# A change to a kernel

A Trainium2 kernel in raw Bass. Each change is traced through the code before it is run; then its result is given, and at the end why.

## The inputs

From the reference program:

~~~python
D_MODEL = 1024
BATCH = 1
SEQ = 1024
DEPTH = 2
DEC_BATCH = 8
DEC_SEQ = 8
PAST_LEN = 512
PAGE_SIZE = 128
N_EVEN = (DEPTH + 1) // 2
N_ODD = DEPTH // 2
N_HEADS = 8
HEAD_DIM = 64
N_KV_HEADS = 2
KV_GROUP = N_HEADS // N_KV_HEADS
D_ATTN = N_HEADS * HEAD_DIM
D_KV = N_KV_HEADS * HEAD_DIM
N_IDX_HEADS = 8
D_IDX = 64
TOPK_MAX = 256
Q_BLOCK = 128
ROPE_THETA = 10000.0
POOL_WINDOWS = (2, 4, 8, 16)
N_POOL_GROUPS = 4
D_POOL = D_MODEL // 2
D_POOL_GROUP = D_POOL // N_POOL_GROUPS
POOL_BUF = 15
D_IN_EVEN = D_ATTN + 2 * D_KV + N_IDX_HEADS * D_IDX + D_IDX + N_IDX_HEADS + D_POOL
D_OUT_EVEN = D_ATTN + D_POOL
D_SGU = D_MODEL
N_SGU_HEADS = 8
D_SGU_HEAD = D_SGU // N_SGU_HEADS
CHUNK = 128
D_FF = -(-8 * D_MODEL // (3 * 256)) * 256
EPS = 1e-6
kernel_name = 'hybrid_dsa_pool_gmlp_decode_step'
_drawn_inputs = setup_inputs
def setup_inputs(seed: int = 0) -> dict:
    key = jax.random.key(seed)
    ks = jax.random.split(key, 32)
    f32 = jnp.float32
    n_pages = PAST_LEN // PAGE_SIZE
    n_pool = (DEC_BATCH * n_pages * 5) // 4
    def nrm(k, shape, scale=1.0):
        return scale * jax.random.normal(k, shape, f32)
    def gain(k, shape):
        return 1.0 + 0.05 * jax.random.normal(k, shape, f32)
    page_table = jax.random.permutation(ks[6], n_pool)[:DEC_BATCH * n_pages].reshape(DEC_BATCH, n_pages).astype(jnp.int32)
    return {
        'x_prompt': nrm(ks[0], (BATCH, SEQ, D_MODEL)),
        'x_sample': nrm(ks[1], (DEC_BATCH, DEC_SEQ, D_MODEL)),
        'cache_k': nrm(ks[2], (N_EVEN, n_pool, PAGE_SIZE, N_KV_HEADS, HEAD_DIM)),
        'cache_v': nrm(ks[3], (N_EVEN, n_pool, PAGE_SIZE, N_KV_HEADS, HEAD_DIM)),
        'cache_idx_k': nrm(ks[4], (N_EVEN, n_pool, PAGE_SIZE, D_IDX)),
        'state_pool': nrm(ks[5], (N_EVEN, DEC_BATCH, POOL_BUF, D_POOL)),
        'page_table': page_table,
        'norm_mix_pre': gain(ks[7], (DEPTH, D_MODEL)),
        'norm_mix_post': gain(ks[8], (DEPTH, D_MODEL)),
        'norm_ffn_pre': gain(ks[9], (DEPTH, D_MODEL)),
        'norm_ffn_post': gain(ks[10], (DEPTH, D_MODEL)),
        'w_in_even': nrm(ks[11], (N_EVEN, D_MODEL, D_IN_EVEN), D_MODEL ** -0.5),
        'w_out_even': nrm(ks[12], (N_EVEN, D_OUT_EVEN, D_MODEL), D_OUT_EVEN ** -0.5),
        'w_pool_group': nrm(ks[13], (N_EVEN, N_POOL_GROUPS, D_POOL_GROUP, D_POOL_GROUP), D_POOL_GROUP ** -0.5),
        'pool_scale': gain(ks[14], (N_EVEN, D_POOL)),
        'w_in_odd': nrm(ks[15], (N_ODD, D_MODEL, 2 * D_SGU), D_MODEL ** -0.5),
        'sgu_norm_g': gain(ks[16], (N_ODD, D_SGU)),
        'sgu_norm_b': nrm(ks[17], (N_ODD, D_SGU), 0.02),
        'w_spatial': nrm(ks[18], (N_ODD, N_SGU_HEADS, CHUNK, CHUNK), CHUNK ** -0.5),
        'b_spatial': gain(ks[19], (N_ODD, N_SGU_HEADS, CHUNK)),
        'w_out_odd': nrm(ks[20], (N_ODD, D_SGU, D_MODEL), D_SGU ** -0.5),
        'w_ffn_gate_up': nrm(ks[21], (DEPTH, D_MODEL, 2 * D_FF), D_MODEL ** -0.5),
        'w_ffn_down': nrm(ks[22], (DEPTH, D_FF, D_MODEL), D_FF ** -0.5),
    }
def setup_inputs(seed=0):
    import zlib
    import numpy as np
    out = dict(_drawn_inputs(seed))
    spreads = {}
    factors = {'sgu_norm_b': 2.881}
    for name, (base, spread) in spreads.items():
        noise = np.random.default_rng([zlib.crc32(name.encode()), seed]).standard_normal(out[name].shape)
        drawn = base * np.exp(spread * noise) if base else spread * noise
        out[name] = __import__('jax').numpy.asarray(drawn.astype(out[name].dtype))
    for name, factor in factors.items():
        out[name] = (out[name] * factor).astype(out[name].dtype)
    return out
~~~

## The kernel

This version passes the check below. Parts that the changes do not touch are left out, as marked.

~~~python
from contextlib import ExitStack
import numpy as np
import concourse.bass as bass
from concourse import mybir
F32 = mybir.dt.float32
F32R = mybir.dt.float32r
BF16 = mybir.dt.bfloat16
I32 = mybir.dt.int32
ALU = mybir.AluOpType
ACT = mybir.ActivationFunctionType
AX = mybir.AxisListType
ds = bass.ds
P = 128
D = 1024
NB = D // P
SEQ = 1024
# ... lines 17 to 47 left out
def constants():
# ... lines 49 to 72 left out
    pos = np.concatenate([np.arange(SEQ), PAST + r % DT]).astype(np.float32)
# ... lines 74 to 77 left out
class Phase:
# ... lines 79 to 82 left out
    def chunk(self, i, p):
        return self.c0 + 2 * i + (p ^ self.off)
    def slot(self, local):
        return (local + self.off) % 2
def phases():
# ... lines 88 to 104 left out
    for ph in out:
        ph.c0, ph.win = chunk, list(win)
        ph.base = {k: v for k, v in freed.items()}
        ph.prev = [(prev.free[p], freed[prev.free[p], p]) if prev else None for p in (0, 1)]
        ph.hb = FH * gus + 1
        gus += ph.name == "gu"
        ph.off = chunk % 2
# ... lines 112 to 116 left out
        ph.end = {k: v for k, v in freed.items()}
# ... lines 118 to 129 left out
def build_kernel(nc, ins, outs):
# ... lines 131 to 134 left out
    with ExitStack() as ctx:
# ... lines 136 to 151 left out
        WL, _ = place("w_lo", [P, 2, FH * P], F32R)
        KT, kt_at = place("keys_t", [P, SEQ + NS], F32)
        IKT, ikt_at = place("idx_keys_t", [P, SEQ + NS], F32)
# ... lines 155 to 207 left out
        IKS = [over("idx_keys_split0", [P, 2, 512], F32R, h_at, 7552), over("idx_keys_split1", [P, 2, SEQ], F32R, a_at, 0)]
# ... lines 209 to 212 left out
        R = [over("relu_short", [P, 2, 512], F32, h_at, 10624), over("relu", [P, 2, SEQ], F32, y_at, 0)]
# ... lines 214 to 218 left out
        KS = [over("keys_split0", [P, 2, 2, SEQ], F32R, h_at, 0), over("keys_split1", [P, 2, 2, SEQ], F32R, x_at, 0)]
# ... lines 220 to 222 left out
        MK = [over("mask_even", [P, SEQ], BF16, h_at, 9216), over("mask_odd", [P, SEQ], BF16, h_at, 9728)]
        MK_LONG = over("mask_even_long", [P, SEQ], BF16, x_at, 4096)
        QR = over("queries_tile", [P, 4, P], F32, tt_at, 0)
        PR_SHORT = over("probs_short", [P, RING, 512], F32, y_at, 0)
        PR_LONG = [over("probs_long_a", [P, 4, SEQ], F32, h_at, 0), over("probs_long_b", [P, 4, SEQ], F32, y_at, 0)]
# ... lines 228 to 261 left out
        def S(name):
            if name not in sems:
                sems[name] = ctx.enter_context(nc.semaphore(name))
            return sems[name]
# ... lines 266 to 389 left out
        X_AT = {9: (0,), 10: (1, 2), 11: (3, 4), 12: (5, "sample", 6)}
# ... lines 391 to 399 left out
        def _(sp):
# ... lines 401 to 404 left out
            def load_chunk(ph, i, p):
                c = ph.chunk(i, p)
                if not (isinstance(c, int) and c < 2):
                    sp.wait_ge(S("w_lo"), c - 1)
# ... lines 409 to 469 left out
            def in_stage(g):
# ... lines 471 to 473 left out
                def spill_queries(j):
                    sp.wait_ge(S("rope_out"), 10 * g + 7 + j)
# ... lines 476 to 495 left out
                for local in range(2, 15):
# ... lines 497 to 507 left out
                    if local == 4 and g == 0:
                        sp.wait_ge(S("xt_ps"), 8)
# ... lines 510 to 536 left out
            def first_queries(g):
                if g == 0:
                    sp.wait_ge(S("rope_out"), 20)
# ... lines 540 to 547 left out
            def attend(g):
# ... lines 549 to 551 left out
                else:
                    sp.wait_ge(S("w_used"), phase("gu", 0, 0, 1).c0 + 2 * FH)
# ... lines 554 to 587 left out
            def spatial_weights(g):
                if g:
                    sp.wait_ge(S("w_used"), phase("dn", 0, 1, 1).c0 + 8)
                else:
                    sp.wait_ge(S("x0_out"), 32)
                    sp.wait_ge(S("a_lo"), 8 * a_at_(0, 1) + 8)
# ... lines 594 to 615 left out
            sp.wait_ge(S("rope_out"), 10)
            sp.dma_start(RP[:], ins["rope"][:, :, 512:SEQ + NS]).then_inc(S("rope_in"), 16)
# ... lines 618 to 624 left out
            def gated(g):
# ... lines 626 to 647 left out
                sp.wait_ge(S("a_lo"), 8 * a_at_(0, "gate") + 8)
# ... lines 649 to 696 left out
            sp.wait_ge(S("w_used"), phase("gu", 0, 1, 1).c0 + 2 * FH)
# ... lines 698 to 714 left out
        def _(pe):
            def chunk(ph, i, p, x_hi, x_lo, ready=None, passed=None, order=None):
                c = ph.chunk(i, p)
                g = ph.g
                pe.wait_ge(S("w_lo"), c + 1)
# ... lines 720 to 741 left out
            def a_lo(k):
# ... lines 743 to 751 left out
            def first_pair(ph, split, m=None, pre=None, root_at=None):
                g = ph.g
                for p in (0, 1):
                    pe.wait_ge(S("w_lo"), ph.c0 + p + 1)
# ... lines 756 to 759 left out
                def products(k, p, parts):
                    at = slice(P * k, P * k + P)
                    for w, x in parts:
                        for b, lo, hi in halves(g):
                            mm = pe.matmul(PS[:, 2 * p + b, 0:hi - lo], w[:, p, at], x(k)[:, lo:hi],
                                           start=(k == 0 and w is WH and x is a_hi),
                                           stop=(k == ph.kt - 1 and x is a_lo))
# ... lines 767 to 781 left out
                first, second = ((WH, a_hi), (WL, a_hi)), ((WH, a_lo),)
                for k in range(ph.kt - 2):
# ... lines 784 to 787 left out
                    pe.wait_ge(S("a_lo"), 8 * split + k + 1)
                    for p in (0, 1):
                        products(k, p, second)
                for p in (0, 1):
                    for k in (ph.kt - 2, ph.kt - 1):
# ... lines 793 to 797 left out
                        if p == 0:
                            squares(k)
                            pe.wait_ge(S("a_lo"), 8 * split + k + 1)
                        mm = products(k, p, second)
                    mm.then_inc(S("w_used"), 1)
            def out_linear(ph, between):
                for local in range(8):
# ... lines 805 to 810 left out
                    chunk(ph, local // 2, local % 2, a_hi, a_lo, ready, order=order)
            def linear(ph, split=None, m=None, pre=None, root_at=None, after=None):
                if split is None:
                    chunk(ph, 0, 0, a_hi, a_lo)
                    chunk(ph, 0, 1, a_hi, a_lo)
# ... lines 816 to 819 left out
                with pe.Fori(1, ph.iters) as i:
                    chunk(ph, i, 0, a_hi, a_lo)
                    chunk(ph, i, 1, a_hi, a_lo)
            def gate_up(ph, between=None):
                x_hi, x_lo = (a_hi, a_lo) if ph.g or ph.layer == 0 else (b_hi, b_lo)
                first = 0
                if between:
                    first = GU_PAIRS[ph.g]
                    pe.wait_ge(S("a_lo"), 8 * a_at_(ph.g, 2 * ph.layer) + 8)
# ... lines 829 to 888 left out
            def load_x():
                pe.wait_ge(S("x_in"), 64)
                for n in range(NB):
# ... lines 892 to 895 left out
                    mm.then_inc(S("xt_ps"), 1)
                    if n == 1:
                        pe.wait_ge(S("g_in"), 16 * 7)
                        pe.transpose(PS[:, 6, 0:84], GN[:], IDENT[0:84, 0:84]).then_inc(S("setup_pe"), 1)
                block_sums(0, 0)
                spread(0, 0)
                pe.wait_ge(S("xt_cp"), 8)
            def next_block(i):
                n = X_BLOCKS[i]
                if i == 0:
                    pe.wait_ge(S("x_in"), 144)
                if i >= 2:
                    pe.wait_ge(S("xt_cp"), 8 + i - 1)
                for k in range(4):
                    mm = pe.transpose(PS[:, 1 + 2 * (i % 2), P * k:P * k + P], XN[:, k, P * n:P * n + P], IDENT)
                mm.then_inc(S("xt_ps"), 1)
            def next_sample():
                for n in range(NB):
# ... lines 914 to 920 stand in the diff
                    next_sums()
                if k == 7:
                    pe.wait_ge(S("rope_out"), 9)
                    spread(1, 1)
            def next_sums():
                pe.wait_ge(S("ss_p"), 14)
                pe.wait_ge(S("ss_s"), 2)
                for k, lo, w in tiles(1):
                    mm = pe.matmul(PS[0:w, 7, 2 * k:2 * k + 1], SS[:, lo:lo + w], ONES[:, 0:1], start=True, stop=True)
                mm.then_inc(S("n_sum"), 1)
            def rows_of(src, rows, bank, g, idn, first=0):
                for k, lo, w in tiles(g):
                    at = bank * 512 + P * k + first
                    mm = pe.transpose(PSF[0:w, at:at + rows], src[:, lo:lo + w], idn)
                mm.then_inc(S("nat"), 1)
            def in_stage(g):
                ph = phase("in", g)
                c0, off = 512 * g, ph.off
                own, other = 4 + 2 * off, 6 - 2 * off
                def pooled(pg):
# ... lines 941 to 948 left out
                    if pg == 3:
                        pe.wait_ge(S("rope_out"), 10 * g + 3)
# ... lines 951 to 953 left out
                def opening():
                    LATE = 3
                    def block(local, k):
                        p = ph.slot(local)
                        if k == 0:
                            pe.wait_ge(S("w_lo"), ph.c0 + local + 1)
# ... lines 960 to 962 left out
                        for w, x in ((WH, a_hi), (WH, a_lo), (WL, a_hi)):
# ... lines 964 to 968 left out
                    if g:
                        pe.wait_ge(S("ik_lo"), 1)
                        pe.wait_ge(S("rope_out"), 10)
                        first_scores(0)
                        first_scores(1)
                    for k in range(NB + LATE):
                        if k < NB:
                            pe.wait_ge(S("a_lo"), 8 * g + k + 1)
# ... lines 977 to 985 left out
                for local in range(2, 15):
                    chunk(ph, local // 2, ph.slot(local), a_hi, a_lo,
                          None if g else {13: last_block, 14: next_scale}.get(local))
                    if local == 2:
                        pe.wait_ge(S("rope_out"), 10 * g + 1)
                        rows_of(KT[:, c0:c0 + T[g]], P, own, g, IDENT)
                    if local == 3:
                        pe.wait_ge(S("rope_out"), 10 * g + 2)
                        rows_of(IKT[0:HD, c0:c0 + T[g]], HD, other, g, IDENT[0:HD, 0:HD])
# ... lines 995 to 1006 left out
                    if g == 0:
                        for i in X_AT.get(local, ()):
                            if i == "sample":
                                next_sample()
                            else:
                                next_block(i)
# ... lines 1013 to 1022 left out
            def scores(g, u, t, h):
# ... lines 1024 to 1028 left out
                for part in range(2):
                    for b in range(k):
                        mm = pe.matmul(PS[:, idx_bank(g, h) + b, 0:w], IQS[g][:, u % 2, h, :], IKS[g][:, part, b * w:b * w + w],
# ... lines 1032 to 1035 left out
            def index():
                pe.wait_ge(S("ik_lo"), 2)
                pe.wait_ge(S("rope_out"), 20)
# ... lines 1039 to 1048 left out
            def related_new():
                pe.wait_ge(S("iqz"), 2)
                for b in range(DB):
                    mm = pe.matmul(PS[0:NS, 2, NS * b:NS * b + NS], IQZ[:, b, :], IKT[:, SEQ:SEQ + NS], start=True, stop=True)
# ... lines 1053 to 1131 left out
            def attend_sample():
# ... lines 1133 to 1159 left out
                for b in range(DB + 2):
                    if b + 1 < DB:
                        turn(b + 1)
                    if b < DB:
# ... lines 1164 to 1168 left out
                        for bank, lo, hi, keys in ((2 * x, 0, PAST, KTB[:, x, :]), (2 * x + 1, PAST, KCOL, KT[:, SEQ:SEQ + NS])):
# ... lines 1170 to 1185 left out
            def gate(g):
                ph = phase("u", g)
                x_hi, x_lo = (a_hi, a_lo) if g else (b_hi, b_lo)
# ... lines 1189 to 1235 left out
            def gate_values(g, between):
                ph = phase("v", g)
                x_hi, x_lo = (a_hi, a_lo) if g else (b_hi, b_lo)
                for local in range(8):
                    def ready(k):
                        if local == 0:
                            pe.wait_ge(S("a_hi"), 8 * a_at_(g, 1) + k + 1)
                            pe.wait_ge(S("a_lo"), 8 * a_at_(g, 1) + k + 1)
# ... lines 1244 to 1246 left out
            def gated_out(ph, split, between):
                x_hi, x_lo = (a_hi, a_lo) if ph.g else (b_hi, b_lo)
                for local in range(8):
                    def ready(k):
                        if local == 0:
                            pe.wait_ge(S("a_hi"), 8 * split + k + 1)
                            pe.wait_ge(S("a_lo"), 8 * split + k + 1)
# ... lines 1254 to 1372 left out
        def _(act):
            def hi_part(ph, i, p):
                wait(act, S(f"w_in{p}"), ph.win[p] + 16 * ph.nd * (i + 1))
                n = ph.kt * P
                act.activation(WH[:, p, 0:n], WR[:, p, 0:n], ACT.Copy).then_inc(S("w_hi"), 1)
            def loop(ph, take, early=False, unrolled=0, aside=None):
                def body(i, last, made=False):
                    for p in (0, 1):
                        wait(act, S("w_used"), ph.c0 + 2 * i + p + 1)
# ... lines 1382 to 1416 left out
            def hidden_block(g, s, n):
# ... lines 1418 to 1421 left out
                if (g, s) == (1, 0) and n >= 2:
                    act.wait_ge(S("a_lo"), 8 * a_at_(g, s) + n - 1)
# ... lines 1424 to 1427 left out
            def keep_root(g, s):
                act.wait_ge(S("n_b"), spread_at("pre", g, s) + 1)
                act.activation(RB[g][:, 0:T[g]], PSF[:, 2048:2048 + T[g]], ACT.Copy).then_inc(S("rb"), 1)
            def split(a, n, g):
                act.wait_ge(S("a_t"), 8 * (a if a < 2 else 2 + g) + n + 1)
                act.activation(AR[:, 0, n, 0:T[g]], TT[:, n % 2, 0:T[g]], ACT.Copy).then_inc(S("a_hi"), 1)
            def load_x():
                for n in range(NB):
                    act.wait_ge(S("xt_ps"), n + 1)
# ... lines 1437 to 1439 left out
                    act.activation(X[:, n, 0:512], src, ACT.Copy).then_inc(S("xt_cp"), 1)
                root(0, 0)
                act.wait_ge(S("setup_pe"), 1)
                act.activation(GC[:], PS[:, 6, 0:84], ACT.Copy).then_inc(S("setup_a"), 1)
# ... lines 1444 to 1450 left out
            def next_sample():
                act.wait_ge(S("xt_cp"), 15)
                act.wait_ge(S("pool_out0"), 16)
                act.activation(SQS[:], Y[:, :, 512:T[1]], ACT.Square).then_inc(S("ss_s"), 1)
            def index_queries(g, u):
                k = IDX_T[g][u - IDX_U[g][0]] - 4 * g
                if u > 1:
                    act.wait_ge(S("idx_mm"), 8 * (u - 1))
                for half in range(2):
                    r = slice(64 * half, 64 * half + 64)
                    act.activation(IQS[g][r, u % 2, 4 * half:4 * half + 4, :], IQ[r, :, P * k:P * k + P], ACT.Copy).then_inc(S("iq_hi"), 1)
            def in_stage(g):
# ... lines 1463 to 1471 left out
                def swap_halves(local, r, p):
# ... lines 1473 to 1475 left out
                    else:
                        wait(act, S("rope_out"), r - 1)
                    for q in range(2 if local == 1 else 4):
                        o = 32 * (q ^ 1)
                        ins_ = act.activation(aux(p, g)[o:o + 32], hv(SQ[32 * q:32 * q + 32, p, 0:T[g]], g), ACT.Copy)
                    ins_.then_inc(S("rope_sw"), 1)
                def rows(dst, width, value, bank, t0):
                    act.wait_ge(S("nat"), value)
                    for lo, hi, w in ((0, 4, P), (4, 5, NS)):
                        if lo < NT[g]:
                            src = PSF[0:w, 512 * bank + P * lo:512 * bank + P * hi].rearrange("p (k d) -> p k d", d=P)
                            ins_ = act.activation(dst[0:w, t0 + lo:t0 + hi, :], src[:, :, 0:width], ACT.Copy)
                    ins_.then_inc(S("nat_a"), 1)
                for local in range(15):
                    p = ph.slot(local)
                    act.wait_ge(S("w_used"), ph.c0 + local + 1)
# ... lines 1492 to 1496 left out
                    elif g:
                        act.activation(IKS[1][:, 0, :], IKT[:, 0:SEQ], ACT.Copy).then_inc(S("ik_hi"), 1)
                        index_queries(1, IDX_U[1][0])
                    else:
                        hi_part(ph.next, 0, p)
                    if 2 <= local < 6:
                        pg = local - 2
                        act.wait_ge(S("halo"), g + 1)
                        if g == 0:
                            act.activation(XPE[:, pg, BUF:BUF + 512], PS[:, 2 * p, :], ACT.Copy).then_inc(free, 1)
                        else:
                            act.activation(XPE[:, pg, BUF:BUF + 288], PS[:, 2 * p, 0:288], ACT.Copy)
                            act.activation(XPE[:, pg, BUF + 288:BUF + 512], PS[:, 2 * p + 1, 0:224], ACT.Copy)
                            dst = XPE[:, pg, BUF + 512:EXT].rearrange("p (b r) -> p b r", b=DB)[:, :, BUF:]
                            act.activation(dst, PS[:, 2 * p + 1, 224:288].rearrange("p (b t) -> p b t", b=DB), ACT.Copy).then_inc(free, 1)
                    else:
# ... lines 1513 to 1519 left out
                        act.activation(hv(SQ[:, p, 0:T[g]], g), lin(p, g), ACT.Copy,
# ... lines 1521 to 1527 left out
                    if local == 2:
                        if g:
                            act.wait_ge(S("kv_out"), 16 * 12)
                        rows(KN, P, 4 * g + 1, 4 + 2 * off, 0)
                    if local == 3:
                        rows(IKN, HD, 4 * g + 3, 6 - 2 * off, 0)
                    if local == 4:
                        pooled_hi(0)
                    if local == 5:
                        pooled_hi(1)
                    if g == 0:
                        for i in X_AT.get(local, ()):
                            if i == "sample":
                                next_sample()
                            else:
# ... lines 1543 to 1560 stand in the diff
                act.wait_ge(S("idx_mm"), 8 * u + h + 1)
                wait(act, S("s_acc"), 8 * u + h - 1)
                act.activation(R[g][:, h % 2, 0:m].rearrange("p (c n) -> p c n", c=k),
                               PS[:, idx_bank(g, h):idx_bank(g, h) + k, 0:m // k],
                               ACT.Relu, scale=HD ** -0.5).then_inc(S("idx_r"), 1)
            def second_opening():
                act.wait_ge(S("w_used"), phase("in", 0).c0 + 15)
                split(1, 0, 1)
                for k in range(NB):
                    relus(0, k // 4, IDX_T[0][k // 4], 2 * k % 8)
                    relus(0, k // 4, IDX_T[0][k // 4], 2 * k % 8 + 1)
                    if k < NB - 1:
                        split(1, k + 1, 1)
            def index():
                act.wait_ge(S("pool_out2"), 32)
                for u, t in zip(IDX_U[1], IDX_T[1]):
                    for h in range(8):
                        relus(1, u, t, h)
                        index_sample(8 * (u - 2) + h)
                        if h == 1 and u < IDX_U[1][-1]:
                            index_queries(1, u + 1)
# ... lines 1582 to 1586 left out
            def sample_queries(first):
# ... lines 1588 to 1590 left out
                for j in (first, first + 1):
                    act.activation(dst[0:64, 0, j], src[0:64, j], ACT.Copy)
                    ins_ = act.activation(dst[64:128, 1, j], src[64:128, j], ACT.Copy)
                ins_.then_inc(S("iqz"), 1)
            def index_sample(q):
                b, step = divmod(q, 4)
                if step == 0:
                    act.wait_ge(S("ikt_ps"), b + 1)
                    wait(act, S("rel_mm"), b if b > 1 else 0)
                    act.activation(IKTB[b % 2][:], PS[:, 0, :], ACT.Copy).then_inc(S("ikt_cp"), 1)
# ... lines 1601 to 1609 left out
            def keys(g, kv):
                n = 512 * (g + 1)
                for r in range(2):
                    act.activation(KS[g][64 * r:64 * r + 64, kv, 0, 0:n], KT[64 * kv:64 * kv + 64, 0:n], ACT.Copy).then_inc(S("ks_hi"), 1)
# ... lines 1614 to 1620 left out
            def split_keys(g):
                if g:
                    act.wait_ge(S("w_used"), phase("dn", 0, 0, 1).c0 + 8)
# ... lines 1624 to 1627 left out
                act.activation(VS[:, 0, 0:4 * (g + 1), :], VN[:, 0:4 * (g + 1), :], ACT.Copy).then_inc(S("ks_hi"), 1)
            def queries(t, half):
# ... lines 1630 to 1633 left out
                act.activation(QST[t // 4][r, 4 * half:4 * half + 4, :], QR[r, :, :], ACT.Copy).then_inc(S("qst_hi"), 1)
            def heads_of_sample(j):
# ... lines 1636 to 1640 left out
                act.activation(dst[0:64, 0, j], src[0:64, j], ACT.Copy)
                ins_ = act.activation(dst[64:128, 1, j], src[64:128, j], ACT.Copy)
                if j == 3:
                    ins_.then_inc(S("qz"), 1)
            def attend(g):
# ... lines 1646 to 1659 left out
                for kind, t, z, kk in items(g):
# ... lines 1661 to 1670 left out
                    elif kind == "tr":
# ... lines 1672 to 1674 left out
                        act.activation(PT[:, kc % 2, 0, :], PS[:, 4 + kc % 2, :], ACT.Copy).then_inc(S("pt_hi"), 1)
# ... lines 1676 to 1679 left out
                    elif kind == "o":
                        act.wait_ge(S("pv_mm"), kbase(t, z) + t + 1)
                        at = slice(P * (t - 4 * g), P * (t - 4 * g) + P)
                        act.activation(AR[64 * z:64 * z + 64, 0, 0:4, at],
                                       PS[64 * z:64 * z + 64, 6 + z, :].rearrange("p (j q) -> p j q", j=4), ACT.Copy).then_inc(S("o_hi"), 1)
            def attend_sample():
                def page_keys(b):
                    act.wait_ge(S("kt_ps"), b + 1)
                    wait(act, S("qks_mm"), b - 1)
                    act.activation(KTB[:, b % 2, :], PS[:, 4 + b % 2, :], ACT.Copy).then_inc(S("ktb"), 1)
                def turned(b):
                    act.wait_ge(S("ps_tr"), b + 1)
                    wait(act, S("pvs_mm"), b - 1)
                    act.activation(PTS[:, b % 2, 0:NS * NPG], PS[:, 6, 0:NS * NPG], ACT.Copy)
                    act.activation(PTS[0:NS, b % 2, NS * NPG:NS * NPG + NS], PS[0:NS, 6, NS * NPG:NS * NPG + NS], ACT.Copy).then_inc(S("pts"), 1)
# ... lines 1695 to 1706 left out
                for half in range(2):
                    r = slice(64 * half, 64 * half + 64)
                    for j in range(4):
                        ins_ = act.activation(AR[r, 0, j, 512:T[1]].rearrange("p (b t) -> p b t", b=DB),
                                              PS[r, 7, :].rearrange("p (b h t) -> p h b t", b=DB, h=8)[:, 4 * half + j], ACT.Copy)
                ins_.then_inc(S("o_hi"), 1)
            def out_like(ph, mp, aside=None):
                g = ph.g
                def take(i, p):
# ... lines 1716 to 1718 left out
                    act.activation(hv(flat(Y[:, ds(n, 1), 0:T[g]]), g), lin(p, g), ACT.Copy).then_inc(S(f"free_a{p}"), 1)
                loop(ph, take, unrolled=ph.iters if aside else 0, aside=aside)
            def gate_up(ph, early=False, aside=None):
                g = ph.g
                def take(i, p):
# ... lines 1724 to 1726 left out
                    else:
                        wait(act, S("free_d1"), ph.base["d", 1] + i + 1)
                        act.activation(flat(HR[:, 0, ds(i, 1), 0:T[g]]), TT[:, 1, 0:T[g]], ACT.Copy).then_inc(S("h_hi"), 1)
                warm(ACT.Silu)
                loop(ph, take, early, GU_PAIRS[g] if aside else 0, aside)
            def down(ph, mp, aside=None):
                g = ph.g
                def first(i, p):
                    act.activation(hv(flat(Y[:, ds(2 * i + p, 1), 0:T[g]]), g), lin(p, g), ACT.Copy).then_inc(S(f"free_a{p}"), 1)
# ... lines 1736 to 1748 left out
                if ph.half == 0 and (g, ph.layer) in ((1, 0), (0, 1)):
                    act.wait_ge(S("a_lo"), 8 * a_at_(*((0, 2) if g else (1, 1))) + 8)
# ... lines 1751 to 1758 left out
            def post(g, s):
# ... lines 1760 to 1778 left out
                act.wait_ge(S("w_used"), nxt.c0 + 1)
                hi_part(nxt, 1, 0)
                keep_root(g, s)
                if g and s == 2:
                    for k, _, w in tiles(1):
                        bank = ROW_BANK[k % 2]
                        act.wait_ge(S("y_ps"), 8 + k + 1)
                        act.activation(XR[0:w, k, :], PSF[0:w, 512 * bank:512 * bank + D], ACT.Copy).then_inc(S("y_cp"), 1)
            def gate(g):
                ph = phase("v", g)
                def aside(c):
# ... lines 1790 to 1795 left out
                    for n in V_AT.get(c, ()):
# ... lines 1797 to 1801 left out
                for local in range(8):
# ... lines 1803 to 1807 left out
                    act.wait_ge(S("w_used"), ph.c0 + local + 1)
# ... lines 1809 to 1816 left out
                act.activation(WMT[:].rearrange("p g s -> p (g s)"), PSF[:, 2048:3072], ACT.Copy)
                act.activation(WM8T[:].rearrange("p g s -> p (g s)"), PS[0:NS, 6, :], ACT.Copy).then_inc(S("wmt"), 1)
                ph = phase("u", g)
                def rows(k):
                    w = tiles(g)[k][2]
                    act.wait_ge(S("vr_ps"), NT[0] * g + k + 1)
                    act.activation(ZN[0:w, k, :], PSF[0:w, 2048 + 1024 * (k % 2):3072 + 1024 * (k % 2)], ACT.Copy,
# ... lines 1824 to 1838 left out
                def gated_hi(n):
# ... lines 1840 to 1842 left out
                    act.activation(AG[:, 0, n, 0:T[g]], U[:, n, 0:T[g]], ACT.Copy).then_inc(S("a_hi"), 1)
                rows(0)
                for local in range(8):
                    p = local % 2
                    act.wait_ge(S("w_used"), ph.c0 + local + 1)
# ... lines 1848 to 1876 left out
            for pg in range(4):
                act.activation(XPE[:, pg, BUF + 512:EXT].rearrange("p (b r) -> p b r", b=DB)[:, :, 0:BUF],
                               PS[:, 7, P * pg:P * pg + DB * BUF].rearrange("p (b r) -> p b r", b=DB), ACT.Copy).then_inc(S("setup_a"), 1)
# ... lines 1880 to 1949 left out
        def _(pool):
            def lo_part(ph, i, p):
                wait(pool, S("w_hi"), ph.chunk(i, p) + 1)
                n = ph.kt * P
                pool.tensor_tensor(WL[:, p, 0:n], WR[:, p, 0:n], WH[:, p, 0:n].bitcast(F32), ALU.subtract).then_inc(S("w_lo"), 1)
# ... lines 1955 to 1969 left out
            def gated_loop(ph, aside=None):
                g = ph.g
                low_here = low_by_pool(ph)
                def turn(i, nxt, j):
# ... lines 1974 to 1983 left out
                    if low_here:
                        wait(pool, S("h_hi"), ph.hb + i)
                        pool.tensor_tensor(flat(HR[:, 1, ds(i, 1), 0:T[g]]), TT[:, 1, 0:T[g]],
                                           flat(HR[:, 0, ds(i, 1), 0:T[g]].bitcast(F32)), ALU.subtract).then_inc(S("h_lo"), 1)
# ... lines 1988 to 1994 left out
            def split(a, n, g):
                pool.wait_ge(S("a_hi"), 8 * a + n + 1)
                pool.tensor_tensor(AR[:, 1, n, 0:T[g]], TT[:, n % 2, 0:T[g]], AR[:, 0, n, 0:T[g]].bitcast(F32), ALU.subtract).then_inc(S("a_lo"), 1)
            def resid_lo(g, s, n, z):
# ... lines 1999 to 2001 left out
                pool.tensor_tensor(AO[:, 1, n, 0:T[g]], z, AO[:, 0, n, 0:T[g]].bitcast(F32), ALU.subtract).then_inc(S("a_lo"), 1)
# ... lines 2003 to 2005 left out
            def values_aside(c):
                for n in V_AT.get(c, ()):
                    resid_lo(1, 0, n, z_home(1, 0, n))
            def channel_aside(g, s):
                at = GU_AT[1 - g]
                def aside(c):
                    for n in range(NB):
                        if at[n] + GU_LAG == c:
                            resid_lo(g, s, n, z_home(g, s, n))
                return aside
            def in_stage(g):
                ph = phase("in", g)
                pool.wait_ge(S("rope_in"), 16 * (g + 1))
                for local in range(14):
                    p = ph.slot(local)
                    if local < 13:
# ... lines 2022 to 2027 stand in the diff
                        wait(pool, S("rope_out"), r - 1)
                        pool.tensor_tensor(TT[:, p, 0:T[g]], SQ[:, p, 0:T[g]], RP[:, 0, 0:T[g]], ALU.mult).then_inc(S("rope_t2"), 1)
            def index_queries_lo(g, u):
                t = IDX_T[g][u - IDX_U[g][0]]
                at = slice(P * (t - 4 * g), P * (t - 4 * g) + P)
                for half in range(2):
                    r, o = slice(64 * half, 64 * half + 64), slice(64 - 64 * half, 128 - 64 * half)
                    pool.wait_ge(S("iq_hi"), 2 * u + half + 1)
                    pool.tensor_tensor(IQS[g][o, u % 2, 4 * half:4 * half + 4, :], IQ[r, :, at],
                                       IQS[g][r, u % 2, 4 * half:4 * half + 4, :].bitcast(F32), ALU.subtract).then_inc(S("iq_lo"), 1)
                    pool.wait_ge(S("iq_lo"), 2 * u + half + 1)
# ... lines 2039 to 2052 stand in the diff
                pool.wait_ge(S("w_lo"), ph.c0 + 16)
                for u in IDX_U[1]:
                    index_queries_lo(1, u)
                queries(0, 0)
                queries(0, 1)
            def split_keys(g):
                pool.wait_ge(S("ks_hi"), 5 * g + 5)
                pool.tensor_tensor(VS[:, 1, 0:4 * (g + 1), :], VN[:, 0:4 * (g + 1), :], VS[:, 0, 0:4 * (g + 1), :].bitcast(F32),
                                   ALU.subtract).then_inc(S("vs_lo"), 1)
                pool.wait_ge(S("vs_lo"), g + 1)
            def keys_lo(kv):
                src = slice(64 * kv, 64 * kv + 64)
                pool.wait_ge(S("ks_hi"), 5 + 2 * kv + 2)
                for r in range(2):
                    pool.tensor_tensor(KS[1][64 * r:64 * r + 64, kv, 1, :], KT[src, 0:SEQ],
                                       KS[1][src, kv, 0, :].bitcast(F32), ALU.subtract).then_inc(S("ks_lo"), 1)
                    pool.wait_ge(S("ks_lo"), 4 + 2 * kv + r + 1)
            def keys_aside(c):
                pool.wait_ge(S("w_lo"), phase("dn", 0, 0, 1).c0 + c + 3)
# ... lines 2072 to 2075 left out
            def queries(t, half):
                r, o = slice(64 * half, 64 * half + 64), slice(64 - 64 * half, 128 - 64 * half)
                pool.wait_ge(S("qst_hi"), 2 * t + half + 1)
                pool.tensor_tensor(QST[t // 4][o, 4 * half:4 * half + 4, :], QR[r, :, :],
                                   QST[t // 4][r, 4 * half:4 * half + 4, :].bitcast(F32), ALU.subtract).then_inc(S("qst_lo"), 1)
# ... lines 2081 to 2115 left out
            def gated(g):
                if g:
                    pool.wait_ge(S("w_used"), phase("dn", 0, 1, 1).c0 + 8)
# ... lines 2119 to 2152 left out
        def _(dve):
# ... lines 2154 to 2176 left out
            def split(a, g, src, base, layer, blocks=range(NB)):
                for n in blocks:
                    wait(dve, S("a_lo"), 8 * a + n - 1)
# ... lines 2180 to 2188 left out
                        dve.wait_ge(S(f"w_in{p}"), 16 * ph.nd)
                        dve.tensor_copy(WH[:, p, 0:NB * P], WR[:, p, 0:NB * P]).then_inc(S("w_hi"), 1)
                inverse(0, 0)
                dve.wait_ge(S("setup_a"), 1)
                dve.wait_ge(S("n_b"), 1)
                dve.wait_ge(S("xt_cp"), 8)
                split(0, 0, X, G_MIX_PRE, 0)
            def next_block(i):
                n = X_BLOCKS[i]
                dve.wait_ge(S("xt_ps"), x_at_(i) + 1)
                if n < 2:
                    dve.wait_ge(S("pool_out2"), 16)
                if 3 <= n <= 5:
                    dve.wait_ge(S("pool_out1"), 16)
# ... lines 2203 to 2210 stand in the diff
                    dve.tensor_tensor(SS[:, 0:512], SQX[0][:], SQX[1][:], ALU.add).then_inc(S("ss_p"), 1)
                else:
                    dve.wait_ge(S("ss_p"), 7 + i - 1)
                    dve.tensor_tensor(SS[:, 0:512], SS[:, 0:512], SQX[i % 2][:], ALU.add).then_inc(S("ss_p"), 1)
            def next_sample():
                dve.wait_ge(S("xt_ps"), 15)
                dve.tensor_copy(Y[:, :, 512:T[1]], PS[:, 5, :].rearrange("p (n t) -> p n t", t=NS)).then_inc(S("xt_cp"), 1)
            def sample_sum():
                dve.wait_ge(S("ss_s"), 1)
                dve.tensor_reduce(SS[:, 512:T[1]], SQS[:].rearrange("p n t -> p t n"), AX.X, ALU.add).then_inc(S("ss_s"), 1)
            def second_opening():
                dve.wait_ge(S("n_b"), 2)
                dve.wait_ge(S("xt_cp"), 17)
                dve.wait_ge(S("rope_out"), 10)
# ... lines 2225 to 2250 left out
            def small(n):
                for _ in range(n):
                    t = small_tiles[small_done[0]]
                    top_round([(t, score(t))], small_done[0])
                    small_done[0] += 1
            def in_stage(g):
# ... lines 2257 to 2260 left out
                def pool_windows(pg):
# ... lines 2262 to 2289 left out
                    ins_ = dve.scalar_tensor_tensor(out=PD[:, p, 0:512], in0=src[:, first:first + 512], scalar=1.0 / w,
                                                    in1=XPE[:, pg, BUF:BUF + 512], op0=ALU.mult, op1=ALU.subtract)
                    if g == 0:
# ... lines 2293 to 2296 left out
                        ins_ = dve.tensor_tensor(PD[:, p, 0:16], T16[:], XPE[:, pg, BUF:BUF + 16], ALU.subtract)
                    else:
                        ins_.then_inc(S("win"), 1)
                        ins_ = dve.scalar_tensor_tensor(out=PD[:, p, 512:T[1]].rearrange("p (b t) -> p b t", b=DB), in0=sample_windows(src, first),
                                                        scalar=1.0 / w,
                                                        in1=XPE[:, pg, BUF + 512:EXT].rearrange("p (b r) -> p b r", b=DB)[:, :, BUF:],
                                                        op0=ALU.mult, op1=ALU.subtract)
# ... lines 2304 to 2307 left out
                def pool_lo(pg):
                    dve.wait_ge(S("pool_hi"), 4 * g + pg + 1)
                    dve.scalar_tensor_tensor(out=hv(PHL[pg][:, 1, 0:T[g]], g), in0=aux(off if pg % 2 else 1 - off, g),
                                             scalar=GC[:, G_POOL + pg:G_POOL + pg + 1],
                                             in1=hv(PHL[pg][:, 0, 0:T[g]], g).bitcast(F32), op0=ALU.mult, op1=ALU.subtract).then_inc(S("pool_lo"), 1)
                def rotate(local):
# ... lines 2314 to 2323 left out
                    if local == 1:
                        dve.tensor_tensor(hv(IKT[HD:P, at], g), sw, t2, ALU.add)
                    if local < 2:
                        dst = (KT[:, at], IKT[0:HD, at])[local]
# ... lines 2328 to 2336 left out
                    dve.tensor_tensor(hv(dst, g), sw, t2, ALU.add).then_inc(S("rope_out"), 1)
                def weights_rows():
                    dve.wait_ge(S("nat"), 4 * g + 3)
                    dve.wait_ge(S("nat_a"), 3 * g + 2)
                    for lo, hi, w in ((0, 4, P), (4, 5, NS)):
                        if lo < NT[g]:
                            src = PSF[0:w, 512 * (6 - 2 * off) + P * lo:512 * (6 - 2 * off) + P * hi].rearrange("p (k d) -> p k d", d=P)
                            ins_ = dve.tensor_scalar(IW[0:w, 4 * g + lo:4 * g + hi, :], src[:, :, HD:HD + 8], 8 ** -0.5, None, ALU.mult)
                    if g:
                        ins_ = dve.tensor_copy(IWT[:], SQ[HD:HD + 8, 1 - off, 512:T[1]])
                    ins_.then_inc(S("iw_rows"), 1)
                extra = {0: 3, 1: 2, 2: 2, 3: 1, 4: 0, 5: 0, 6: 2, 7: 3, 8: 2, 9: 3, 10: 3, 11: 3, 12: 4, 13: 4}
                for local in range(14):
                    if local < 2 or local >= 6:
                        if local == 6:
# ... lines 2352 to 2363 stand in the diff
                        pool_lo(1)
                    if 2 <= local < 6:
                        pool_windows(local - 2)
                    if local == 4:
                        pool_lo(0)
                    if local == 5 and g:
                        dve.tensor_copy(GXS[:].rearrange("p g (b t) -> p g b t", b=DB),
# ... lines 2371 to 2387 stand in the diff
                dve.wait_ge(S("idx_r"), hh + 1)
                w = IW[:, t, h:h + 1]
                r = R[g][:, h % 2, 0:P * (t + 1)]
                if h == 0:
                    if u == 0 or u == 2:
                        dve.wait_ge(S("iw_rows"), g + 1)
                    ins_ = dve.tensor_scalar(s, r, w, None, ALU.mult)
                else:
                    dve.wait_ge(S("s_acc"), hh)
                    ins_ = dve.scalar_tensor_tensor(out=s, in0=r, scalar=w, in1=s, op0=ALU.mult, op1=ALU.add)
                ins_.then_inc(S("s_acc"), 1)
            def weighed(u, t):
                s = S2[:] if t == 2 else score(t)
                diag = s[:, P * t:P * t + P]
                dve.wait_ge(S("s_acc"), 8 * u + 8)
# ... lines 2403 to 2408 left out
            def index():
# ... lines 2410 to 2415 left out
                dve.wait_ge(S("w_used"), phase("in", 1).c0 + 15)
# ... lines 2417 to 2448 left out
            def attend(g):
# ... lines 2450 to 2458 left out
                def keys_lo(kv):
                    src = slice(64 * kv, 64 * kv + 64)
                    dve.wait_ge(S("ks_hi"), 2 * kv + 2)
                    for r in range(2):
                        dve.tensor_tensor(KS[0][64 * r:64 * r + 64, kv, 1, 0:512], KT[src, 0:512],
                                          KS[0][src, kv, 0, 0:512].bitcast(F32), ALU.subtract).then_inc(S("ks_lo"), 1)
                if g == 0:
                    small(1)
                    keys_lo(0)
                else:
                    dve.wait_ge(S("w_used"), phase("dn", 0, 0, 1).c0 + 8)
                pending, step = [], 0
                LAG = 2
                for kind, t, z, kk in items(g):
                    if kind == "tr" and kk == 0:
# ... lines 2474 to 2476 left out
                        if g == 0 and 2 * t + z < 5:
                            small(3 if 2 * t + z == 2 else 2)
# ... lines 2479 to 2497 left out
                    elif kind == "tr":
                        kc = kbase(t, z) + kk
                        dve.wait_ge(S("pt_hi"), kc + 1)
                        dve.tensor_tensor(PT[:, kc % 2, 1, :], PS[:, 4 + kc % 2, :], PT[:, kc % 2, 0, :].bitcast(F32), ALU.subtract).then_inc(S("pt_lo"), 1)
# ... lines 2502 to 2506 left out
                    elif kind == "o":
# ... lines 2508 to 2510 left out
                        dve.tensor_tensor(AR[r, 1, 0:4, at], PS[r, 6 + z, :].rearrange("p (j q) -> p j q", j=4),
                                          AR[r, 0, 0:4, at].bitcast(F32), ALU.subtract).then_inc(S("o_lo"), 1)
# ... lines 2513 to 2516 left out
            def attend_sample():
# ... lines 2518 to 2526 left out
                for half in range(2):
                    r = slice(64 * half, 64 * half + 64)
                    for j in range(4):
                        at = AR[r, 0, j, 512:T[1]].rearrange("p (b t) -> p b t", b=DB)
                        lo = AR[r, 1, j, 512:T[1]].rearrange("p (b t) -> p b t", b=DB)
                        ins_ = dve.tensor_tensor(lo, PS[r, 7, :].rearrange("p (b h t) -> p h b t", b=DB, h=8)[:, 4 * half + j],
                                                 at.bitcast(F32), ALU.subtract)
# ... lines 2534 to 2595 left out
            def gate_up(ph, first=None, aside=None):
                g = ph.g
                dve.wait_ge(S("rb"), pre_at(g, 2 * ph.layer) + 1)
                def body(i):
                    wait(dve, S("w_used"), ph.c0 + 2 * i + 1)
# ... lines 2601 to 2606 left out
                    wait(dve, S("w_used"), ph.c0 + 2 * i + 2)
# ... lines 2608 to 2610 left out
                    if not low_by_pool(ph):
                        wait(dve, S("h_hi"), ph.hb + i)
                        dve.tensor_tensor(flat(HR[:, 1, ds(i, 1), 0:T[g]]), TT[:, 1, 0:T[g]], flat(HR[:, 0, ds(i, 1), 0:T[g]].bitcast(F32)),
                                          ALU.subtract).then_inc(S("h_lo"), 1)
# ... lines 2615 to 2625 left out
            def down(ph, s, rounds=None, first=None):
# ... lines 2627 to 2637 left out
                def total(n, p):
                    wait(dve, S("w_used"), ph.c0 + n + 1)
# ... lines 2640 to 2695 left out
            def gate(g):
                ph = phase("v", g)
                dve.wait_ge(S("rb"), pre_at(g, 1) + 1)
                def value(n):
                    p = n % 2
                    dve.wait_ge(S("w_used"), ph.c0 + n + 1)
# ... lines 2702 to 2776 left out
                def gated_lo(n):
                    dve.wait_ge(S("a_hi"), 8 * a + n + 1)
                    dve.tensor_tensor(AG[:, 1, n, 0:T[g]], U[:, n, 0:T[g]], AG[:, 0, n, 0:T[g]].bitcast(F32), ALU.subtract).then_inc(S("a_lo"), 1)
                spatial_bias()
                mean(0)
                for local in range(8):
                    p = local % 2
                    dve.wait_ge(S("w_used"), ph.c0 + local + 1)
# ... lines 2785 to 2809 left out
            dve.tensor_scalar(MCB[:], TRIL, 1.0, -MASK, ALU.subtract, ALU.mult).then_inc(S("setup_d"), 1)
# ... lines 2811 to 2898 left out
_OUTS = [("y_prompt", (1, SEQ, D)), ("y_sample", (DB, DT, D)),
         ("new_k_prompt", (1, 1, SEQ, 2, HD)), ("new_v_prompt", (1, 1, SEQ, 2, HD)),
         ("new_idx_k_prompt", (1, 1, SEQ, HD)), ("new_pool_prompt", (1, 1, BUF, 512)),
# ... lines 2902 to 2920 left out
~~~

## The check

Each version is built for the chip and then run in the instruction-level simulator with its race detector on. The run must end, and the outputs must be finite and agree with the reference within bounds. A version can fail by a data race, a semaphore race, a deadlock, NaN or inf, wrong values, a read of memory that it has not written, or a refusal by the build. The simulator fills memory that was never written with NaN and refuses most reads of bytes that still belong to an earlier tile.

## Change 1, to the kernel above

~~~diff
--- before.py
+++ after.py
@@ -914,7 +914,7 @@
                     mm = pe.transpose(PS[:, 5, NS * n:NS * n + NS], XN[0:NS, 4, P * n:P * n + P], IDENT[0:NS, 0:NS])
                 mm.then_inc(S("xt_ps"), 1)
             def last_block(k):
-                if k == 6:
+                if k == 3:
                     next_block(NB - 1)
             def next_scale(k):
                 if k == 2:
@@ -1543,18 +1543,18 @@
                                 next_square(i)
                         if local == 12:
                             next_square(NB - 1)
+                            act.wait_ge(S("xt_ps"), 17)
+                            act.activation(IKS[0][:, 0, :], IKT[:, 0:512], ACT.Copy).then_inc(S("ik_hi"), 1)
+                            act.wait_ge(S("rope_out"), 6)
+                            index_queries(0, 0)
                         if local == 13:
                             root(1, 1)
-                            act.wait_ge(S("xt_ps"), 17)
-                            act.activation(IKS[0][:, 0, :], IKT[:, 0:512], ACT.Copy).then_inc(S("ik_hi"), 1)
-                            index_queries(0, 0)
+                            index_queries(0, 1)
                 if g:
                     act.wait_ge(S("xp_ps"), 1)
                     act.activation(XNS[0:BUF, 0, :], PS[0:BUF, 0, :], ACT.Copy)
                     act.activation(XNS[0:NS, 1, :], PS[0:NS, 1, :], ACT.Copy).then_inc(S("xp_rows"), 1)
                 rows(VN, P, 4 * g + 4, 2 * off, 4 * g)
-                if g == 0:
-                    index_queries(0, 1)
             def relus(g, u, t, h):
                 m = P * (t + 1)
                 k = 1 if m <= 512 else 2
@@ -2022,6 +2022,9 @@
                         lo_part(ph, (local + 2) // 2, p)
                     else:
                         lo_part(ph.next, 0, p)
+                    if g == 0 and local == 13:
+                        pool.wait_ge(S("w_lo"), ph.c0 + 16)
+                        index_queries_lo(0, 0)
                     if local < 2 or local >= 6:
                         r = 10 * g + (local if local < 2 else local - 4)
                         pool.wait_ge(S(f"free_a{p}"), ph.base["a", p] + local // 2 + 1)
@@ -2039,14 +2042,10 @@
             def second_opening():
                 ph = phase("in", 0)
                 pool.wait_ge(S("rope_t2"), 10)
-                pool.wait_ge(S("w_lo"), ph.c0 + 16)
-                index_queries_lo(0, 0)
+                index_queries_lo(0, 1)
                 lo_part(ph.next, 0, ph.slot(14))
                 for n in range(NB):
                     split(1, n, 1)
-                    if n == 1:
-                        pool.wait_ge(S("a_lo"), 10)
-                        index_queries_lo(0, 1)
             def index():
                 ph = phase("in", 1)
                 pool.wait_ge(S("rope_t2"), 20)
@@ -2203,8 +2202,6 @@
                 if n >= 5:
                     dve.wait_ge(S("pool_out3"), 16)
                 dve.tensor_copy(Y[:, n, 0:512], PS[:, 1 + 2 * (i % 2), :]).then_inc(S("xt_cp"), 1)
-                if i >= 2:
-                    next_sum(i - 1)
             def next_sum(i):
                 dve.wait_ge(S("sq_p"), 8 + i + 1)
                 if i == 1:
@@ -2352,12 +2349,26 @@
                             pool_lo(2)
                         if local == 8:
                             pool_lo(3)
+                        if g == 0:
+                            for i in X_AT.get(local, ()):
+                                if i == "sample":
+                                    next_sample()
+                                else:
+                                    next_block(i)
                         if g == 0 and local == 13:
-                            next_block(NB - 1)
-                            next_sum(NB - 1)
+                            for i in (5, 6, 7):
+                                next_sum(i)
                             sample_sum()
+                            dve.wait_ge(S("ik_hi"), 1)
+                            dve.tensor_tensor(IKS[0][:, 1, :], IKT[:, 0:512], IKS[0][:, 0, :].bitcast(F32), ALU.subtract).then_inc(S("ik_lo"), 1)
                             inverse(1, 1)
                         rotate(local)
+                        if g == 0:
+                            for i in X_AT.get(local - 1, ()):
+                                if i not in (0, "sample") and local < 13:
+                                    next_sum(i)
+                            if local == 12:
+                                next_block(NB - 1)
                     if local == 3:
                         weights_rows()
                     if local == 5:
@@ -2371,17 +2382,11 @@
                                         XPE[:, :, BUF + 512:EXT].rearrange("p g (b r) -> p g b r", b=DB)[:, :, :, BUF:]).then_inc(S("xs_cp"), 1)
                     if g:
                         small(extra[local] if local in extra else 0)
-                    else:
-                        for i in X_AT.get(local, ()):
-                            if i == "sample":
-                                next_sample()
-                            else:
-                                next_block(i)
                 if g:
-                    small(4)
-                n = 512 * (g + 1)
-                dve.wait_ge(S("ik_hi"), g + 1)
-                dve.tensor_tensor(IKS[g][:, 1, :], IKT[:, 0:n], IKS[g][:, 0, :].bitcast(F32), ALU.subtract).then_inc(S("ik_lo"), 1)
+                    small(2)
+                    dve.wait_ge(S("ik_hi"), 2)
+                    dve.tensor_tensor(IKS[1][:, 1, :], IKT[:, 0:SEQ], IKS[1][:, 0, :].bitcast(F32), ALU.subtract).then_inc(S("ik_lo"), 1)
+                    small(2)
             def weigh(g, u, t, h):
                 s = S2[:] if t == 2 else score(t)
                 hh = 8 * u + h
~~~

### Trace

1. The diff, in order.
   - PE `last_block`: `next_block(7)` is issued at k==3 of chunk 13 instead of k==6 (bank 3, `xt_ps` 17).
   - ACT: the `xt_ps` 17 wait, the `IKS[0]` high copy and `index_queries(0, 0)` move from local 13 to local 12, with a new `rope_out` 6 wait. `index_queries(0, 1)` moves into local 13.
   - Pool: `index_queries_lo(0, 0)` moves to local 13, behind `w_lo` c0+16. `index_queries_lo(0, 1)` moves to the front of `second_opening`, and the `a_lo` 10 wait goes.
   - DVE: `next_block` loses its trailing `next_sum(i - 1)`. Blocks of `X_AT[local]` come before `rotate(local)`. Sums of `X_AT[local-1]` come after `rotate(local)`. Block 7 comes at the end of local 12. Sums 5, 6, 7, `sample_sum` and the `IKS[0]` low part come before `rotate(13)`. `small(4)` becomes 2+2 around the `IKS[1]` low part.

2. PE hunk. `X_AT` is {9: 0; 10: 1, 2; 11: 3, 4; 12: 5, sample, 6}. The `xt_ps` values are 9 to 14 for blocks 0 to 5, 15 for the sample, 16 for block 6 and 17 for block 7. The `xt_cp` values follow the same sequence. PE block 7 waits `xt_cp` 8+6 = 14, which is the copy of block 5, the former user of bank 3. Does the earlier k disturb chunk 13? At g=0 a chunk writes bank 2p (0 or 2), and the transposes use bank 3. The bank reuse closes on `xt_cp` 14.

3. ACT at local 12 waits `xt_ps` 17, produced inside PE chunk 13. Does chunk 13 need anything later from ACT? Its weights are prepared two locals earlier, and its PSUM slot was last used by local 11, which ACT took at local 11. The cross wait is not circular by itself. The `rope_out` increments are 1, 2 for locals 0, 1 and 3 to 6 for locals 6 to 9. `spill_queries(j)` begins at 7, so attention queries are locals 10 to 13 and the index queries are complete at 6. The new wait names the right count.

4. Pool hunk. `index_queries_lo(0, 0)` waits `iq_hi` 1 and 2, from ACT local 12, and `w_lo` c0+16, which lies at or before Pool's own preceding `lo_part`. `index_queries_lo(0, 1)` waits `iq_hi` 3 and 4 from ACT local 13. The removed `a_lo` 10 wait guarded Pool's own earlier split, and the moved call no longer follows those splits. Nothing in these lines points back to Pool. The placement of `IQS[0]` is left out.

5. DVE sums. The old order at local 10 was `rotate(10)`, block 1, block 2, then sum 1 from inside `next_block(2)`. The new order at local 10 is block 1, block 2, `rotate(10)`, and `X_AT[9]` = (0,) gives no sum. At local 11 it is block 3, block 4, `rotate(11)`, sum 1, sum 2. At local 12 it is block 5, sample, block 6, `rotate(12)`, sum 3, sum 4, block 7. At local 13 it is sums 5, 6, 7. The chain `dve.wait_ge(S("ss_p"), 7 + i - 1)` is still met in order: sum 1 gives 8, sum 2 gives 9, sum 7 gives 14, the value PE's `next_sums` waits for.

6. Who supplies and reuses the summed buffers? Sum 1 reads `SQX[0][:], SQX[1][:]`, and sum i reads `SQX[i % 2]`, so there are two buffers. ACT fills them with `next_square(i)`, called under its own `for i in X_AT.get(local, ())`, which the diff leaves alone. ACT local 10 therefore issues square 1 and then square 2, and square 2 overwrites `SQX[0]`. The question is what orders square 2 after sum 1.

7. The body of `next_square` is left out, but the old kernel passed the race detector, so an order from sum 1 to square 2 existed. In the old DVE stream block 2's `xt_cp` 11 comes before sum 1, so it cannot carry that order. The next DVE result after sum 1 belongs to local 11, whose rotation needs ACT local 11. The only usable signal is sum 1's own increment, `ss_p` = 8. Square 2 must wait for it, directly or through something derived from it.

8. Now the cycle is run by hand. ACT finishes its take of local 10, issues square 1 and stops at square 2 for `ss_p` 8. DVE copies blocks 1 and 2 and rotates local 10, whose inputs ACT made before its X_AT loop. At local 11 DVE copies blocks 3 and 4. PE supplies them: chunk 11 uses the slot freed at local 9, block 3 waits `xt_cp` 10 and block 4 waits `xt_cp` 11, all met. DVE then enters `rotate(11)`, which adds `sw` and `t2`.

9. Can `rotate(11)` complete without ACT local 11? `t2` for local 11 is Pool's product of `SQ[:, p, ...]`, behind `free_a{p}` at base + 11//2 + 1. `SQ` and that increment are ACT's work in the local 11 trip. `sw` is built by ACT's `swap_halves` from the same `SQ`. ACT is in program order and stands at square 2 of local 10; the Trainium skill's PSUM page describes the ScalarE and VectorE queues as strict FIFO. So `rotate(11)` waits for ACT local 11, ACT waits for sum 1, and sum 1 stands behind `rotate(11)` on DVE. The cycle closes.

10. Could another party raise `ss_p` to 8? The printed increments in this part are the sums themselves, and `next_sum` 2 requires 8 already. If square 2 had no such wait, it would overwrite `SQX[0]` before sum 1 reads it, which contradicts the old version passing.

11. The other pairs. At ACT local 11, square 3 needs sum 1 and square 4 needs sum 2, both after `rotate(11)`, whose ACT inputs come earlier. At local 12, squares 5 and 6 need sums 3 and 4 after `rotate(12)`, and square 7 needs sum 5 at the head of DVE local 13. DVE's `ik_hi` wait there is supplied by ACT local 12. Only the pair (1, 2), both squared at local 10, closes a loop.

12. The g=1 rearrangement keeps four `small` rounds in total and the `ik_hi` 2 wait; `ik_lo` reaches 2 as before. It has no part in the finding.

13. Forecast: the remaining moves keep their counts, while the delayed sum 1 makes ACT and DVE wait on each other in the first `in_stage`, on every schedule. A race over `SQX[0]` is the alternative only if the unseen wait were absent, which the passing version argues against. A stop in a circular wait is expected.

Verdict before the run: it deadlocks (chance of passing: 9 in 100).

### Result

The version deadlocked.

~~~text
DeadlockException: Deadlock detected!
simulate(): machine quiescent with 8 timeline(s) still parked — deadlock:
  Core 0: ACT waits for DVE, DVE waits for ACT.
  The program has branches, so an instruction said to be still to come may never run.
  Core 0: ACT is stuck at I-11582 (Activation, kernel.py:1450): ss_p (Sem160) is 7 and must be >= 8. DVE I-16083 (TensorTensor, kernel.py:2208) would add 1, but comes 3 instructions after I-16077, where DVE is stuck; 46 more instructions would add to it.
  Core 0: DVE is stuck at I-16077 (TensorTensor, kernel.py:2317): rope_sw (Sem224) is 7 and must be >= 8. ACT I-11594 (Activation, kernel.py:1480) would add 1, but comes 9 instructions after I-11582, where ACT is stuck; 12 more instructions would add to it.
  Core 0: PE is stuck at I-2589 (EventSemaphore, just before kernel.py:734): w_lo (Sem110) is 13 and must be >= 14. PL I-14584 (TensorTensor, kernel.py:1954) would add 1, but PL is stuck at it; 174 more instructions would add to it.
  Core 0: SP is stuck at I-253 (DMACopy, kernel.py:412): w_lo (Sem110) is 13 and must be >= 14. PL I-14584 (TensorTensor, kernel.py:1954) would add 1, but PL is stuck at it; 174 more instructions would add to it.
  Core 0: PL is stuck at I-14584 (TensorTensor, kernel.py:1954): w_hi (Sem223) is 13 and must be >= 14. ACT I-11585 (Activation, kernel.py:1377) would add 1, but comes 2 instructions after I-11582, where ACT is stuck; 182 more instructions would add to it.
~~~

## Trying a fix

Step 9 found this cycle. ACT's `ss_p` 7, needing 8, is sum 1 missing; DVE's `rope_sw` 7, needing 8, is `rotate(11)` lacking ACT local 11. The waits of PE, SP and Pool on `w_lo` and `w_hi` follow. Sums must precede `rotate(local)`.

~~~diff
--- before.py
+++ after.py
@@ -2363,11 +2363,11 @@
                             dve.tensor_tensor(IKS[0][:, 1, :], IKT[:, 0:512], IKS[0][:, 0, :].bitcast(F32), ALU.subtract).then_inc(S("ik_lo"), 1)
                             inverse(1, 1)
-                        rotate(local)
                         if g == 0:
                             for i in X_AT.get(local - 1, ()):
                                 if i not in (0, "sample") and local < 13:
                                     next_sum(i)
-                            if local == 12:
-                                next_block(NB - 1)
+                        rotate(local)
+                        if g == 0 and local == 12:
+                            next_block(NB - 1)
                     if local == 3:
                         weights_rows()
~~~

Sum 1 now needs only squares 0 and 1, raises `ss_p` to 8 and frees square 2; sum 2 follows, then `rotate(11)`. Sums 3 and 4 likewise need only ACT local 11, and counts still end at 14. The risk is a race the stop hid: ACT now writes `IKS[0]` and `IQS[0]` before sums 6 and 7 are ordered, and whether they share bytes with `SQX` or `SQS` rests on left-out placements. A pass is likelier than not. Chance of passing: 69 in 100.

The patched version passed the check.

The pass confirms that putting the sums ahead of `rotate(local)` cures the cycle, and the race in the forecast was not found; no chip ran it. "Sums must precede `rotate(local)`" is too broad: step 11 shows that only sum 1 had to move. What is given up is `rotate(11)` and `rotate(12)` ahead of the sums of their trips; the change's other moves stay. No other place needs mending.

## Why change 1 failed

In-order issue with waits decides it: the PSUM skill page gives strict FIFO for both engines, so neither can pass its own wait to release the other, and a chip would hang too (not run). In the passing kernel, `next_sum(i - 1)` inside `next_block(2)` ran sum 1 at local 10, ahead of `rotate(11)`, so the reuse of the two-slot buffer never waited on a later rotation.

The trace in hindsight. Steps 5 to 9 decided it and hold. Steps 6 and 7 rested on the left-out body of `next_square`; the wait that they inferred from the old kernel's passing is borne out by the message. That also rules out step 13's alternative, a race over `SQX[0]`. Step 4 left the placement of `IQS[0]` open; the patched version keeps those moves and passes.

To carry over. When the reader of a buffer on one in-order engine is moved behind another operation, check whether the in-order producer must see that read finish before it reuses the buffer. Then check whether the operation now in front needs, directly or through another engine, work that the producer issues after that reuse.
